# Transformer block with top-k indexed attention, convolution branch and gated feed-forward network

A Trainium2 kernel in Tile, and a series of changes to it. Each change is traced through the code, then its result is given.

The kernel projects the modulated input as fp16 high and low parts on TensorE, scores keys for query blocks 2 to 15, and narrows a per-row threshold in `topk` by counting on ScalarE and VectorE. `conv` computes the convolution branch into `m_d`, while `attention` walks the blocks in `ORDER`, and `mix` combines both branches and stores `h2_d`. The feed-forward part forms each blocked product with seven multiplications, fed by `prep_w` and `prep_h` from rings of slots (`raws`, `sums`, `temps`, `prods`, `outs`). Python generators interleave these jobs in the traced code; Tile derives the waits for tile accesses and gives a slot at a tile's first write. If `flags` finds an unexpected count, the `tc.If` branch repeats the selection exactly with `general_topk`.

## The inputs

The reference program's inputs, by name, type and shape:

~~~text
x: float32 [1, 2048, 1024]
c: float32 [1, 1024]
w_ada: float32 [1, 1024, 6144]
b_ada: float32 [1, 6144]
w_in: float32 [1, 1024, 2472]
conv_w: float32 [1, 3, 512]
attn_norm_g: float32 [1, 512]
conv_norm_g: float32 [1, 512]
w_out: float32 [1, 1024, 1024]
ln1_g: float32 [1, 1024]
ln1_b: float32 [1, 1024]
w_gate: float32 [1, 1024, 2816]
w_up: float32 [1, 1024, 2816]
w_down: float32 [1, 2816, 1024]
ln2_g: float32 [1, 1024]
ln2_b: float32 [1, 1024]
~~~

## The kernel

This version passes the check below. Parts that the changes do not touch are left out, as marked.

~~~python
import math
from contextlib import ExitStack
from itertools import chain
from statistics import NormalDist
import numpy as np
import concourse.bass as bass
import concourse.tile as tile
from concourse import mybir
from concourse._compat import with_exitstack
F32 = mybir.dt.float32
F16 = mybir.dt.float16
BF16 = mybir.dt.bfloat16
I32 = mybir.dt.int32
AF = mybir.ActivationFunctionType
ALU = mybir.AluOpType
AX = mybir.AxisListType
PSUM = bass.MemoryType.PSUM
DRAM = bass.MemoryType.DRAM
P = 128
D = 1024
S = 2048
NB = S // P
KT = D // P
NCH = 4
CH = 512
H = 8
DH = 64
IH = 8
ID = 32
TOPK = 256
DFF = 2816
NF = DFF // P
NP = NF // 2
G1N = 424
ALPHA = 2.0 ** 0.25
EPS = 1e-5
NEG = -1e30
WS = 64.0
SS2 = 2.0 ** 80
WI_SCALE = float(np.float32(IH ** -0.5 * ID ** -0.5)) * SS2
FIRST, MOREX = 7, 9
XB, BB = 5, 3
RAW0, XR, WRB = 8, 3, 3
HNEXT = 3
PULL = 20
TGT = 252.0
NITER = 8
CLIP = 0.04
PROBE = 2
DVE_SHARE = 0.42
GROUPS = [(2, 3, 4, 5), (6, 7, 8), (9, 10)]
LATE = [(11, 12, 13), (14, 15)]
ORDER = [2, 4, 7, 0, 10, 1, 9, 3, 8, 5, 6, 11, 13, 12, 15, 14]
EARLY_ATT = (3, 3, 0)
KEEP, LAG, LB, MB, PB, EARLY, MXP = 3, 2, 2, 4, 5, 1, 400
MIXR = [0, 1, 2, 3]
TAIL = 10
FILL = [4, 2]
HM = (1, 2, 6, 5, 7, 3, 4)
H1V = (7, 5, 6)
H1G = (1, 3, 2)
LASTG = [(10, 1)]
C_ID = 0
C_BLK = 128
C_MASK = 256
C_ROPE_C = 384
C_ROPE_S = C_ROPE_C + NB * 16
C_Z = C_ROPE_S + NB * 16
C_SL = C_Z + NB
C_N = C_SL + NB
C_EXP = C_N + NB
C_IOTA = C_EXP + NB
C_DELTA = C_IOTA + 8
C_END = C_DELTA + 8
# ... lines 75 to 99 left out
def bits():
    return np.broadcast_to((1 << np.arange(30, -1, -1)).astype(np.int32), (P, 31)).copy()
def ties():
    return np.broadcast_to(-(np.arange(S) + 1).astype(np.float16), (P, S)).copy()
def rsqrt(V, pool, dst, src, eps):
    n = dst.shape[1]
    v = pool.tile([P, n], F32, tag=f"rv{n}", name="rv", bufs=2)
    y = pool.tile([P, n], F32, tag=f"ry{n}", name="ry", bufs=2)
    a = pool.tile([P, n], F32, tag=f"rw{n}", name="rw", bufs=2)
    i = pool.tile([P, n], I32, tag=f"ri{n}", name="ri", bufs=2)
    V.tensor_scalar(v, src, eps, None, op0=ALU.add)
    V.tensor_scalar(i, v.bitcast(I32), 1, None, op0=ALU.logical_shift_right)
    V.tensor_scalar(y.bitcast(I32), i, -1.0, float(0x5F3759DF), op0=ALU.mult, op1=ALU.add)
    V.tensor_scalar(v, v, -0.5, None, op0=ALU.mult)
    for k in range(3):
        V.tensor_tensor(a, y, y, op=ALU.mult)
        V.tensor_tensor(a, a, v, op=ALU.mult)
        V.scalar_tensor_tensor(dst if k == 2 else y, a, 1.5, y, op0=ALU.add, op1=ALU.mult)
@with_exitstack
def body(ctx: ExitStack, tc: tile.TileContext, A, out, force=False):
    nc = tc.nc
    V, S_, G, T = nc.vector, nc.scalar, nc.gpsimd, nc.tensor
    dma = nc.sync.dma_start
    def dram(name, shape, dt):
        pool = ctx.enter_context(tc.tile_pool(name="d_" + name, bufs=1, space=DRAM))
        return pool.tile(shape, dt, name=name)
    qi_d = [dram(f"qi_d{b}", [P, IH * P], F16) for b in range(NB)]
    q_d = [dram(f"q_d{b}", [P, H * P], F16) for b in range(NB)]
    u_d = [dram(f"u_d{b}", [P, (b + 1) * P], BF16) for b in range(2, NB)]
    s_d = [dram(f"s_d{b}", [P, (b + 1) * P], F32) for b in range(2, NB)]
    m_d = [dram(f"m_d{c}", [P, 4, 4, 2, P], F16) for c in range(NCH)]
    xn_d = [dram(f"xn_d{b}", [P, D], F32) for b in range(NB)]
    h2_d = [dram(f"h2_d{b}", [P, KT * P], F32) for b in range(NB)]
    t_d = {m: dram(f"t_d{m}", [P, 2, 4, CH], F16) for m in HM[3:]}
    t1_d = {m: dram(f"t1_d{m}", [P, 2, 4, CH], F16) for m in HM}
    g_d2 = [{m: dram(f"gg_d{g}_{m}", [P, 4, NP, 2, P], F16) for m in HM} for g in range(2)]
    cp = ctx.enter_context(tc.tile_pool(name="cp", bufs=1))
    attn = ctx.enter_context(ExitStack())
    kp = attn.enter_context(tc.tile_pool(name="kp", bufs=1))
    ct = kp.tile([P, C_END], F32, name="ct")
    ident = ct[:, C_ID:C_ID + P]
    ident16 = cp.tile([P, P], F16, name="ident16")
    ones = cp.tile([P, P], F32, name="ones")
    G.memset(ones, 1.0)
    epst = cp.tile([P, 1], F32, name="epst")
    G.memset(epst, EPS)
    epsw = cp.tile([P, 1], F32, name="epsw")
    G.memset(epsw, EPS * WS * WS)
    pp = cp.tile([P, 92], F32, name="pp")
# ... lines 149 to 151 left out
    sc2e = cp.tile([P, KT], F32, name="sc2e")
    sh2e = cp.tile([P, KT], F32, name="sh2e")
    g_d = [dram(f"g_d{i}", [P, D], F32) for i in range(2)]
    k1T = kp.tile([P, S], F16, name="k1T")
    k2T = kp.tile([72, S], F16, name="k2T")
    vst = kp.tile([P, NB, 129], F16, name="vst")
    flag = kp.tile([P, NB], F32, name="flag")
    hpa = attn.enter_context(tc.tile_pool(reuse_waits="tile", name="hpa", bufs=1))
    sa = kp.tile([P, KT], F32, name="sa")
    sb = kp.tile([P, KT], F32, name="sb")
    front = ExitStack()
    hp = front.enter_context(tc.tile_pool(reuse_waits="tile", name="hp", bufs=1))
    psf = front.enter_context(tc.tile_pool(reuse_waits="tile", name="psf", bufs=1, space=PSUM))
    scoring = ExitStack()
    psx = scoring.enter_context(tc.tile_pool(reuse_waits="tile", name="psx", bufs=1, space=PSUM, side="right"))
    ca = cp.tile([P, KT], F32, name="ca")
    def bank():
        return psf.tile([P, CH], F32, tag="b", name="b", bufs=BB)
    def tbank():
        return psf.tile([P, 1024], F16, tag="b", name="tb", bufs=BB)
    p1 = ExitStack()
    wp = p1.enter_context(tc.tile_pool(name="wp", bufs=1))
    start = ExitStack()
    rp0 = start.enter_context(tc.tile_pool(name="rp0", bufs=1, side="right"))
    def raw(n, name):
        return rp0.tile([P, n], F32, tag="raw", name=name, bufs=RAW0)
    def split_w(dst_hi, dst_lo, w):
        S_.activation(dst_hi, w, AF.Copy, scale=WS)
        V.scalar_tensor_tensor(dst_lo, w, WS, dst_hi, op0=ALU.mult, op1=ALU.subtract)
    w1h = wp.tile([P, KT, G1N], F16, name="w1h")
    w1l = wp.tile([P, KT, G1N], F16, name="w1l")
    def load_w1(ks):
        for k in ks:
            r = raw(G1N, f"w1r{k}")
            dma(r, A["w1"][k * P:(k + 1) * P, 0:G1N])
            split_w(w1h[:, k], w1l[:, k], r)
    th = wp.tile([P, KT], F32, name="th")
# ... lines 189 to 193 left out
    def ada_acc(j, q):
        acc = rp0.tile([P, 2 * P], F32, tag="ada", name=f"ada{j}{q}", bufs=2)
        cs = slice(j * D + q * 2 * P, j * D + (q + 1) * 2 * P)
        for h in range(2):
            w = rp0.tile([P, 4, 2 * P], F32, tag="wa", name=f"wa{j}{q}_{h}", bufs=8)
# ... lines 199 to 206 left out
    def ada_col(ps, acc, j, k0, n, dst, plus):
        for k in range(n):
            T.matmul(ps[:, k:k + 1], acc[:, k * P:(k + 1) * P], ones[:, 0:1], start=True, stop=True)
        V.scalar_tensor_tensor(dst, ps[:, 0:n], plus, b_ada[:, j * KT + k0:j * KT + k0 + n], op0=ALU.add, op1=ALU.add)
    def ada_rest():
        for j in (3, 4, 2, 5):
            for hh in range(2):
                cs = slice(j * D + hh * CH, j * D + (hh + 1) * CH)
                acc = vp.tile([P, CH], F32, tag="ada", name=f"ada{j}{hh}", bufs=1)
                for kt in range(KT):
                    w = vp.tile([P, CH], F32, tag="cr", name="wa", bufs=3)
# ... lines 218 to 228 left out
                else:
                    bb = vp.tile([P, CH], F32, tag="cr", name=f"adab{j}{hh}", bufs=3)
# ... lines 231 to 235 left out
    mod1 = [wp.tile([P, 2, 2], F32, name=f"mod1{q}") for q in range(4)]
    def modulate(r, k, E):
        sh, sc = (mod1[k // 2][:, j, k % 2:k % 2 + 1] for j in range(2))
        if E is S_:
            S_.activation(r, r, AF.Identity, scale=sc, bias=sh)
        else:
            E.tensor_scalar(r, r, sc, sh, op0=ALU.mult, op1=ALU.add)
    def new_h(c):
        return [(hpa if c < 2 else hp).tile([P, KT, CH], F16, tag=f"{x}{c}", name=f"{x}{c}", bufs=1) for x in ("hi", "lo")]
    def make_h(c):
        hi, lo = new_h(c)
        for k in range(KT):
            r = wp.tile([P, CH], F32, tag="xr", name=f"xr{c}_{k}", bufs=XR)
# ... lines 249 to 253 left out
    i1 = kp.tile([P, P], BF16, name="i1")
    i4 = i1.unsqueeze(1).broadcast_to([P, 4, P])
    u01 = kp.tile([P, P], BF16, name="u01")
    hts = [new_h(0), new_h(1)]
    first = {b: bank() if b < BB else psx.tile([P, CH], F32, tag="x", name=f"first{b}", bufs=XB) for b in range(FIRST)}
    def take_mod(q):
        pa = psx.tile([P, CH], F32, tag="x", name=f"pa{q}", bufs=XB)
        for j in range(2):
            acc = ada_acc(j, q)
            with tc.high_priority(offset=300):
                ada_col(pa[:, 2 * j:2 * j + 2], acc, j, 2 * q, 2, mod1[q][:, j], float(j))
    def take_x(c, q):
        hi, lo = hts[c]
        for k in (2 * q, 2 * q + 1):
            r = raw(CH, f"xr{c}_{k}")
            dma(r, A["xT"][k * P:(k + 1) * P, c * CH:(c + 1) * CH])
            modulate(r, k, S_ if c else V)
            S_.activation(hi[:, k], r, AF.Copy)
            G.tensor_tensor(lo[:, k], r, hi[:, k], op=ALU.subtract)
# ... lines 273 to 288 left out
    G.tensor_copy(u01, ct[:, C_MASK:C_MASK + P])
    def project(ps, hi, lo, tsl, wh, wl, wsl):
        n = 0
        for k in range(KT):
            for a, b in ((hi, wh), (hi, wl), (lo, wh)):
                T.matmul(ps, a[:, k, tsl], b[:, k, wsl], start=n == 0, stop=n == 3 * KT - 1)
                n += 1
    start.close()
    tks = ExitStack()
    tk = tks.enter_context(tc.tile_pool(name="tk", bufs=1, side="right", reuse_waits="tile"))
    tb_ = scoring.enter_context(tc.tile_pool(name="tb_", bufs=1, side="right", reuse_waits="tile"))
    tie = tb_.tile([P, S], F16, name="tie")
    dma(tie, A["ties"])
    kiT = tb_.tile([P, S], F16, name="kiT")
    wis = tb_.tile([P, NB, IH], F32, name="wis")
    def rope(E, pool, t16, nh, b):
        cosb = ct[:, C_ROPE_C + b * 16:C_ROPE_C + (b + 1) * 16].unsqueeze(1).broadcast_to([P, nh, 16])
        sinb = ct[:, C_ROPE_S + b * 16:C_ROPE_S + (b + 1) * 16].unsqueeze(1).broadcast_to([P, nh, 16])
        ra = pool.tile([P, 10, 16], F32, tag="ra", name="ra", bufs=2)[:, 0:nh]
        rb = pool.tile([P, 10, 16], F32, tag="rb", name="rb", bufs=2)[:, 0:nh]
# ... lines 309 to 312 left out
    def proj1(b):
# ... lines 314 to 320 left out
        t1 = wp.tile([P, G1N], F32, tag="t1", name=f"t1_{b}", bufs=2)
        S_.activation(t1, ps[:, 0:G1N], AF.Copy, scale=1.0 / WS)
        R = t1[:, 0:320].rearrange("p (h d) -> p h d", d=32)
        rope(V, wp, R[:, :, 0:16], 10, b)
        V.tensor_scalar(wis[:, b], t1[:, 416:424], WI_SCALE, None, op0=ALU.mult)
        ks = wp.tile([P, 328], F16, tag="ks", name=f"ks{b}", bufs=2)
# ... lines 327 to 348 left out
        qs = wp.tile([P, IH, 4, ID], F16, tag="qs", name=f"qs{b}", bufs=2)
# ... lines 350 to 354 left out
    def put_qT(pool, qs, dst, name):
        tq = tbank()
        for h in range(IH):
            T.transpose(tq[:, h * P:(h + 1) * P], qs[:, h], ident16)
        qT = pool.tile([P, IH, P], F16, tag="qT", name=name, bufs=1)
        S_.activation(qT.rearrange("p h t -> p (h t)"), tq, AF.Copy)
        dma(dst, qT)
    def projq(b, hi, lo):
# ... lines 363 to 365 left out
        t2 = qp.tile([P, H, DH], F32, tag="t2", name=f"t2_{b}", bufs=2)
        S_.activation(t2, ps.rearrange("p (h d) -> p h d", d=DH), AF.Copy, scale=1.0 / WS)
        rope(V, qp, t2[:, :, 0:16], 8, b)
        qs = qp.tile([P, H, 2, DH], F16, tag="qs", name=f"qq{b}", bufs=2)
# ... lines 370 to 373 left out
    def get_qT(b):
        qT = tb_.tile([P, IH, P], F16, tag="qTr", name=f"qTr{b}", bufs=2)
        dma(qT.rearrange("p h t -> p (h t)"), qi_d[b])
        return qT
    def relu_of(b, h, k0, n, qT, tag, bufs):
        r = tb_.tile([P, 1024], F32, tag=tag, name=tag, bufs=bufs)
        for i in range(0, n, CH):
            ps = psx.tile([P, CH], F32, tag="x", name="xs", bufs=XB)
# ... lines 382 to 385 left out
    def weighted(b, sc, k0, n, qT):
        for h in range(IH):
            r = relu_of(b, h, k0, n, qT, "r", 3)
            prev = sc[:, k0:k0 + n] if h else tie[:, k0:k0 + n]
            V.scalar_tensor_tensor(sc[:, k0:k0 + n], r[:, 0:n], wis[:, b, h:h + 1], prev, op0=ALU.mult, op1=ALU.add)
            yield
    def topk(blocks, scs):
        nb = len(blocks)
        b0 = blocks[0]
        def sm(name, k=1):
            return tk.tile([P, k, nb], F32, tag=f"{name}", name=f"{name}{b0}", bufs=2)
        def cst(c):
            return ct[:, c + b0:c + b0 + nb]
        st6 = tk.tile([P, nb, 6], F32, tag="st6", name=f"st6_{b0}")
        mv = tk.tile([P, nb, 2], F32, tag="mv", name=f"mv_{b0}")
        for i in range(nb):
            m = 2 * TOPK if blocks[i] >= 4 else TOPK
            head = tk.tile([P, 2 * TOPK], F32, tag="sp", name="head")[:, 0:m]
# ... lines 404 to 406 left out
            yield
        mu, sd = sm("mu")[:, 0], sm("sd")[:, 0]
        rsqrt(V, tk, sd, mv[:, :, 1], 1e-30)
        V.scalar_tensor_tensor(sd, sd, SS2, mv[:, :, 1], op0=ALU.mult, op1=ALU.mult)
        V.tensor_scalar(mu, mv[:, :, 0], SS2, None, op0=ALU.mult)
        tcur = sm("tc", 2)
        ends = tk.tile([P, 2, 2, nb], F32, tag="ends", name=f"ends{b0}", bufs=2)
        lo, hi = ends[:, 0], ends[:, 1]
        a, f = sm("a")[:, 0], sm("f")[:, 0]
        which, upper = sm("which", 2), sm("upper", 2)
        cd, ca2 = sm("cd")[:, 0], sm("ca2")[:, 0]
        t = tcur[:, 0]
        cnt = tcur[:, 1]
        V.tensor_tensor(a, sd, cst(C_Z), op=ALU.mult)
        V.tensor_tensor(t, a, mu, op=ALU.add)
        V.scalar_tensor_tensor(lo[:, 0], sd, -6.0, mu, op0=ALU.mult, op1=ALU.add)
        V.scalar_tensor_tensor(hi[:, 0], sd, 8.0, mu, op0=ALU.mult, op1=ALU.add)
        zero, below = sm("zero")[:, 0], sm("below")[:, 0]
        n2 = int(sum(b + 1 for b in blocks) / nb * P * (1 - DVE_SHARE)) // 64 * 64
        big_at, tgt = TOPK - n2 / 2.0, TGT - n2 / 2.0
        V.tensor_scalar(lo[:, 1], cst(C_N), -n2 / 2.0, None, op0=ALU.add)
        V.memset(hi[:, 1], -n2 / 2.0)
        G.memset(zero, 0.0)
        G.memset(below, -2100.0)
        G.memset(upper[:, 0], 0.0)
        G.memset(upper[:, 1], 1.0)
        dd = sm("dd", 2)
        yield
        for it in range(NITER):
            for i, b in enumerate(blocks):
                n = (b + 1) * P
                n1 = n - n2
                j1 = tk.tile([P, 1024], BF16, tag="j1", name="j1", bufs=1)
                j2 = tk.tile([P, 1216], BF16, tag="j2", name="j2", bufs=1)
                S_.activation(j2[:, 0:n2], scs[i][:, n1:n], AF.Sign, bias=t[:, i:i + 1],
                              scale=-1.0, accum_out=ca2[:, i:i + 1])
                V.tensor_scalar(j1[:, 0:n1], scs[i][:, 0:n1], t[:, i:i + 1], None,
                                op0=ALU.is_ge, op1=ALU.add, accum_out=cd[:, i:i + 1])
                yield
            V.scalar_tensor_tensor(cnt, ca2, -0.5, cd, op0=ALU.mult, op1=ALU.add)
            V.scalar_tensor_tensor(which, tcur[:, 1:2].broadcast_to([P, 2, nb]), big_at, upper,
                                   op0=ALU.is_ge, op1=ALU.not_equal)
            V.copy_predicated(ends, which.bitcast(I32).unsqueeze(2).broadcast_to([P, 2, 2, nb]),
                              tcur.unsqueeze(1).broadcast_to([P, 2, 2, nb]))
            if it == NITER - 1:
                break
            V.tensor_tensor(dd, hi, lo, op=ALU.subtract)
            d = dd[:, 0]
            if it == 0:
                V.scalar_tensor_tensor(a, cnt, -tgt, sd, op0=ALU.add, op1=ALU.mult)
                V.tensor_tensor(a, a, cst(C_SL), op=ALU.mult)
                V.tensor_tensor(a, a, t, op=ALU.add)
# ... lines 459 to 476 left out
        r, thr, m8 = sm("rk")[:, 0], sm("thr")[:, 0], tk.tile([P, nb, 8], F32, tag="m8", name=f"m8{b0}")
        ri = tk.tile([P, nb], I32, tag="ri_", name=f"ri{b0}")
        V.tensor_scalar(ri, hi[:, 1], n2 / 2.0 + 0.25, None, op0=ALU.add)
        V.tensor_scalar(r, ri, -1.0, float(TOPK), op0=ALU.mult, op1=ALU.add)
        for i, b in enumerate(blocks):
            n = (b + 1) * P
            sp = tk.tile([P, S], F32, tag="sp", name="sp", bufs=1)
# ... lines 484 to 487 left out
            pick = tk.tile([P, 8], F32, tag="pick", name="pick")
# ... lines 489 to 491 left out
            u = tk.tile([P, S], BF16, tag="u", name="u", bufs=1)
# ... lines 493 to 499 left out
    def scores():
# ... lines 501 to 505 left out
        qts = {}
        def ahead(i):
            if i < len(parts) and parts[i][1] not in qts:
                qts[parts[i][1]] = get_qT(parts[i][1])
# ... lines 510 to 522 left out
        for i, (gi, b, k0, n) in enumerate(parts):
            if gi != cur and gi < early:
# ... lines 525 to 528 left out
                big_t = tb_.tile([P, sum(x + 1 for x in groups[gi]) * P], F32, tag=f"sc{gi % 2}", name=f"sc{gi}")
                col = 0
                scs = []
            if k0 == 0:
# ... lines 533 to 536 left out
                else:
                    sc = tb_.tile([P, S], F32, tag="scl", name=f"scl{b}", bufs=1)[:, 0:(b + 1) * P]
# ... lines 539 to 553 left out
    def late_topk(pool):
        for blocks in LATE:
            big_t = pool.tile([P, max(sum(x + 1 for x in g) for g in LATE) * P], F32, tag="scb", name=f"scb{blocks[0]}")
            scs, col = [], 0
            for b in blocks:
                scs.append(big_t[:, col:col + (b + 1) * P])
                col += (b + 1) * P
                dma(scs[-1], s_d[b - 2])
            yield from topk(blocks, scs)
            settled.update(blocks)
            yield
# ... lines 565 to 592 left out
    wqp = p4.enter_context(tc.tile_pool(name="wqp", bufs=1, side="right", reuse_waits="tile"))
    wqh = wqp.tile([P, KT, 512], F16, name="wqh")
    wql = wqp.tile([P, KT, 512], F16, name="wql")
    def load_wq():
        for k in range(KT):
            r = wp.tile([P, CH], F32, tag="xr", name=f"wqr{k}", bufs=XR)
            dma(r, A["w1"][k * P:(k + 1) * P, G1N:936])
            split_w(wqh[:, k], wql[:, k], r)
    for b in range(FIRST, MOREX):
        if b == 8:
            hts.append(make_h(2))
        first[b] = psx.tile([P, CH], F32, tag="x", name=f"first{b}", bufs=XB)
# ... lines 605 to 612 left out
    wca = p2.enter_context(tc.tile_pool(name="wca", bufs=1, reuse_waits="tile"))
    def load_wc(t, pool, raw_):
        a = pool.tile([P, KT, 384], F16, tag="wch", name=f"wch{t}")
        b = pool.tile([P, KT, 384], F16, tag="wcl", name=f"wcl{t}")
# ... lines 617 to 622 left out
    qp = p3.enter_context(tc.tile_pool(name="qp", reuse_waits="tile", bufs=1))
    wcs = []
    for i in run_jobs([projq(b, *hts[b // 4]) for b in range(NB)]):
        if i == 4:
            wcs.append(load_wc(0, wca, lambda: qp.tile([P, CH], F32, tag="qr", name="qr", bufs=3)))
    p3.close()
    p4.close()
    vp = p2.enter_context(tc.tile_pool(name="vp", reuse_waits="tile", bufs=1))
    halo = vp.tile([P, 4, 2], F32, name="halo")
    G.memset(halo, 0.0)
    def cv(name, dt=F32, n=CH):
        return vp.tile([P, n], dt, tag=name, name=name, bufs=2)
    def conv(c, t, hi, lo, wh, wl):
# ... lines 636 to 660 left out
        pv = bank()
        T.matmul(pv, ct[:, C_BLK:C_BLK + P], g, start=True, stop=True)
        S_.activation(g, pv, AF.Ln, bias=epst)
        S_.activation(g, g, AF.Exp, scale=-0.5)
        V.tensor_tensor(y, y, g, op=ALU.mult)
        m = vp.tile([P, 4, 2, P], F16, tag="m", name="m", bufs=2)
        y4 = y.rearrange("p (a t) -> p a t", t=P)
        S_.activation(m[:, :, 0], y4, AF.Copy)
        V.tensor_tensor(m[:, :, 1], y4, m[:, :, 0], op=ALU.subtract)
        dma(m_d[c][:, :, t], m)
    class Ring:
        def __init__(self, tag, shape, dt):
            self.tag, self.shape, self.dt, self.slots, self.i = tag, shape, dt, [], 0
        def add(self, pool, n):
            self.i = len(self.slots)
            self.slots += [(pool, n)] * n
        def drop(self, pool):
            self.slots = [x for x in self.slots if x[0] is not pool]
            self.i = 0
        def __call__(self, name):
            pool, n = self.slots[self.i % len(self.slots)]
            self.i += 1
            return pool.tile(self.shape, self.dt, tag=self.tag, name=name, bufs=n)
    def root(pool, dst, src, scale, eps):
        n = dst.shape[1]
        v, y, a = (pool.tile([P, n], F32, tag=f"r{x}{n}", name=f"r{x}", bufs=2) for x in "vyw")
# ... lines 687 to 696 left out
    mixed = set()
    begun = [False]
    def out_weights(pool):
        for x, tag in ((0, "hi"), (1, "lo")):
            for i in range(2):
                wo[x].append(hpa.tile([P, 4, D], F16, tag=f"{tag}{i}", name=f"wo{tag}{i}", bufs=1))
        g1b = pool.tile([P, D], F32, name="g1b")
        dma(g1b, g_d[0])
        V.tensor_tensor(sa, ln1g, sc2e, op=ALU.mult)
        V.tensor_tensor(sb, ln1b, sc2e, op=ALU.mult)
        V.tensor_tensor(sb, sb, sh2e, op=ALU.add)
        for k in range(KT):
            for hh in range(2):
                ns = slice(hh * CH, (hh + 1) * CH)
                r = pool.tile([P, CH], F32, tag="wr", name="wr", bufs=WRB)
                dma(r, A["w_out"][k * P:(k + 1) * P, ns])
                V.scalar_tensor_tensor(r, r, nrmg[:, k:k + 1], g1b[:, ns], op0=ALU.mult, op1=ALU.mult)
                split_w(wo[0][k // 4][:, k % 4, ns], wo[1][k // 4][:, k % 4, ns], r)
            yield
    def attention(pool=None, background=None, at_block=None, at_end=None):
# ... lines 717 to 719 left out
        qsts, q2s, uas = Ring("qst", [P, H, P], F16), Ring("q2", [72, H, P], F16), Ring("ua", [P, S], BF16)
        if pool is not None:
            for r in (qsts, q2s, uas):
                r.add(pool, 2)
        def open_aq():
            aq[0] = aw.enter_context(tc.tile_pool(name="aq", reuse_waits="tile", bufs=1))
            if look:
                for r in (qsts, q2s, uas):
                    r.add(aq[0], look)
        psm = at.enter_context(tc.tile_pool(name="psm", reuse_waits="tile", bufs=1, space=PSUM, side="right"))
        def mbank():
            return psm.tile([P, CH], F32, tag="m", name="m", bufs=MB)
# ... lines 732 to 745 left out
        def maxima(b, qst, q2, u):
            n_all = (b + 1) * P
            nck = (n_all + 511) // 512
            mp = sp[0].tile([P, H, 4], F32, tag="mp", name=f"mp{b}", bufs=2)
            for h in range(H):
                for j in range(nck):
# ... lines 752 to 754 left out
                    jk = sp[0].tile([P, CH], BF16, tag="jk", name="jk", bufs=1)
# ... lines 756 to 758 left out
            mx = sp[0].tile([P, 72], F32, tag="mx", name=f"mx{b}", bufs=2)
# ... lines 760 to 766 left out
            pc = sp[0].tile([P, P], F32, tag="pc", name=f"pc{b}", bufs=1)
# ... lines 768 to 771 left out
        def weigh(b, kt, qst, q2, u):
            ksl = slice(kt * P, (kt + 1) * P)
            parts = []
            for g in range(2):
                hs = slice(g * 4, g * 4 + 4)
                pl_ = psa.tile([P, CH], F32, tag="l", name="l", bufs=LB)
                T.matmul(pl_, k1T[:, ksl], qst[:, hs], start=True, stop=False)
                T.matmul(pl_, u[:, ksl], i4, start=False, stop=False)
                T.matmul(pl_, k2T[:, ksl], q2[:, hs], start=False, stop=True)
                p32 = aq[0].tile([P, CH], F32, tag="p32", name="p32", bufs=pb_)
                ph = aq[0].tile([P, CH], F16, tag="ph", name="ph", bufs=2 * lag + 2)
                pr = aq[0].tile([P, CH], F16, tag="pr", name="pr", bufs=2 * lag + 2)
                S_.activation(p32, pl_, AF.Exp, scale=DH ** -0.5)
                S_.activation(ph, p32, AF.Copy)
                for i in range(0, CH, CH // 2):
                    G.tensor_tensor(pr[:, i:i + CH // 2], p32[:, i:i + CH // 2], ph[:, i:i + CH // 2], op=ALU.subtract)
                parts.append((ph, pr))
            return parts
        def values(b, kt, po, *parts):
            for h in range(H):
                g, hh = h // 4, h % 4
                ph, pr = parts[g]
                o = po[:, g, hh * 65:hh * 65 + 65]
                lhs = ph[:, hh * P:(hh + 1) * P]
                T.matmul(o, lhs, vst[:, kt, 64:129], start=kt == 0 and hh == 0, stop=False)
                T.matmul(o[:, 0:64], lhs, vst[:, kt, 0:64], start=False, stop=False)
                T.matmul(o, pr[:, hh * P:(hh + 1) * P], vst[:, kt, 64:129], start=False, stop=kt == b and hh == 3)
        def finish(b, po):
            ov = aq[0].tile([P, 2, 4, 65], F32, tag="ov", name=f"ov{b}", bufs=two)
            S_.activation(ov, po[:, :, 0:260].rearrange("p g (h d) -> p g h d", d=65), AF.Copy)
            o3 = ov.rearrange("p g h d -> p (g h) d")
            sq = aq[0].tile([P, H, DH], F32, tag="asq", name=f"asq{b}", bufs=1)
            V.tensor_tensor(sq, o3[:, :, 0:64], o3[:, :, 0:64], op=ALU.mult)
            ms = ap.tile([P, 2, H], F32, tag="ms", name=f"ms{b}", bufs=2)
# ... lines 806 to 809 left out
            on = ap.tile([P, H, DH], F32, tag="on", name=f"on{b}", bufs=three)
            V.tensor_tensor(on, o3[:, :, 0:64], ms[:, 0].unsqueeze(2).broadcast_to([P, H, DH]), op=ALU.mult)
            return on
        def mix(b, on, x, mc):
# ... lines 814 to 817 left out
            ah = ap.tile([P, 4, P], F16, tag="ah", name=f"ah{b}", bufs=two)
            al = ap.tile([P, 4, P], F16, tag="al", name=f"al{b}", bufs=two)
# ... lines 820 to 823 left out
            z = ap.tile([P, D], F32, tag="z", name=f"z{b}", bufs=1)
            st = ap.tile([P, 2, 6], F32, tag="st", name=f"st{b}", bufs=2)
# ... lines 826 to 839 left out
            mv = ap.tile([P, 2], F32, tag="mv", name=f"mvl{b}", bufs=2)
            V.bn_aggr(mv, st.rearrange("p a b -> p (a b)"))
            rs = ap.tile([P, 1], F32, tag="rs", name=f"rs{b}", bufs=2)
# ... lines 843 to 847 left out
            h2 = ap.tile([P, KT, P], F32, tag="h2", name=f"h2_{b}", bufs=1)
# ... lines 849 to 858 left out
            mixed.add(b)
            yield
        MIXN = 15
        def urgent(job, n):
            with tc.high_priority(offset=MXP):
                advance(job, n)
        def advance(job, n):
            while n > 0 and job[0] is not None:
                try:
                    next(job[0])
# ... lines 869 to 874 left out
        def peak(p):
            if p < NB:
                b = ORDER[p]
                while background is not None and any(b in g for g in LATE) and b not in settled:
                    next(background)
                held[p] = loads(b)
                peaks[p] = [maxima(b, *held[p]), H * ((b + 4) // 4) + 1]
# ... lines 882 to 889 left out
        ap = at.enter_context(tc.tile_pool(name="ap", reuse_waits="tile", bufs=1))
        psa = at.enter_context(tc.tile_pool(name="psa", reuse_waits="tile", bufs=1, space=PSUM))
# ... lines 892 to 898 left out
        for i in range(len(steps) + lag):
            if i < len(steps):
                p, b, kt = steps[i]
                left = b - kt
                if kt == 0:
# ... lines 904 to 910 left out
                    mc = ap.tile([P, 4, 2, P], F16, tag="mc", name=f"mc{b}", bufs=keep)
                    dma(mc, m_d[b // 4][:, b % 4])
                    x = ap.tile([P, D], F32, tag="x", name=f"x{b}", bufs=keep)
# ... lines 914 to 916 left out
            if i >= lag:
                pp_, pb, pk = steps[i - lag]
                if pk == 0:
                    po = psa.tile([P, 2, CH], F32, tag="o", name=f"o{pb}", bufs=1)
# ... lines 921 to 946 left out
        for _ in range(FILL[0]):
            next(fill, None)
        advance(mixes[0], TAIL)
        for _ in range(FILL[1]):
            next(fill, None)
        advance(mixes[0], 999)
        for _ in fill:
            pass
        at.close()
    H1PARTS = [i for i in (1, 0, 3, 2) if ORDER[-1] % 4 != i]
# ... lines 957 to 985 left out
    RIGHT = (1, 7, 5, 6, 2, 4, 3)
    MATS = ("wg", "wu")
    def raw_w(mat, p, r, hh):
        t = raws(f"{mat}{p}_{r}{hh}")
        dma(t, A[mat][2 * p + r][:, hh * CH:(hh + 1) * CH])
        return t
    BLOCKS = ((0, 0), (0, 1), (1, 0), (1, 1))
    def prep_w(p, W, ops=HM, first=BLOCKS, then={}):
        R, Y = {}, {}
        def load(r, hh):
            for mat in MATS:
                R[mat, r, hh] = raw_w(mat, p, r, hh)
        for rh in first:
            load(*rh)
        yield
        for m in HM:
            if m in then:
                load(*then[m])
            for mat in MATS:
                if m == 6 and len(ops) > 1:
                    Y[mat] = sums(f"y{mat}{p}")
                elif m not in ops:
                    continue
                x = left(G, [R.get((mat, *rh)) for rh in BLOCKS], Y.get(mat), m)
                if m in ops:
                    W[mat, m] = w = wring(f"w{mat}{p}_{m}")
                    split_w(w[:, 0], w[:, 1], x)
            yield
    HT = [{}, {}]
    def prep_h(grp, parts=range(4)):
        for i in parts:
            while not {grp * 8 + i, grp * 8 + 4 + i} <= mixed:
                yield
            begun[0] = True
            b = []
            for k in range(2):
                for t in range(2):
                    x = raws(f"hr{grp}{i}{t}{k}")
                    dma(x, h2_d[grp * 8 + t * 4 + i][:, k * CH:(k + 1) * CH])
                    b.append(x)
            y = sums(f"yh{grp}{i}")
            for m in RIGHT:
                x = right(V if grp and m in H1V else G, b, y, m)
                kept = HT[grp].get(m)
                if kept is None:
                    o = outs(f"ht{grp}{i}_{m}").rearrange("p a x t -> p (a x t)").rearrange("p (x n) -> p x n", x=2)
                    hi, lo = o[:, 0], o[:, 1]
                else:
                    hi, lo = (kept[:, z, i].rearrange("p k t -> p (k t)") for z in range(2))
                S_.activation(hi, x, AF.Copy)
                (G if grp and m in H1G else V).tensor_tensor(lo, x, hi, op=ALU.subtract)
                begun[0] = m != RIGHT[-1]
                if kept is None:
                    dma((t1_d if grp else t_d)[m][:, :, i], o)
                yield
    def held_h(pool, grp, ms):
        for m in ms:
            HT[grp][m] = pool.tile([P, 2, 4, 4, P], F16, name=f"h{grp}_{m}")
# ... lines 1044 to 1046 left out
    def after_late():
        yield from late[0]
        while fe[0] is None:
            yield
        yield from prep_w(0, W0, (1, 2, 6, 5), ((0, 1), (0, 0), (1, 0)), {6: (1, 1)})
        yield from prep_h(0)
    def at_block(p):
        if p == NB - 3:
# ... lines 1055 to 1057 left out
            fe[0] = ff.enter_context(tc.tile_pool(name="fe", bufs=1, side="right", reuse_waits="tile"))
# ... lines 1059 to 1061 left out
            pool = early_h[0].enter_context(tc.tile_pool(name="feh", bufs=1, side="right", reuse_waits="tile"))
            held_h(pool, 0, HM[:3])
    def multiply(ps, w, h):
        n = 0
        for k in range(4):
            for x, y in ((0, 0), (0, 1), (1, 0)):
                T.matmul(ps, w[:, x, k * P:(k + 1) * P], h[:, y, :, k], start=n == 0, stop=n == 11)
                n += 1
    def gated(dst, y, x, gate=None):
        if x == 0:
            S_.activation(dst, y, AF.Tanh, scale=0.5 / WS)
            V.scalar_tensor_tensor(dst, dst, 1.0, y, op0=ALU.add, op1=ALU.mult)
        else:
            V.scalar_tensor_tensor(dst, dst if gate is None else gate, 0.5 / WS / WS, y, op0=ALU.mult, op1=ALU.mult)
    def hidden1(bank_, W, h, u, v, g11, space, later=False):
        for m in HM[:4]:
            for x, mat in enumerate(MATS):
# ... lines 1079 to 1093 left out
    def put_g(p, grp, m, x):
        o = outs(f"go{grp}{p}_{m}")
        x4 = x.rearrange("p (a t) -> p a t", t=P)
        S_.activation(o[:, :, 0], x4, AF.Copy)
        (V if (p, grp) in LASTG else G).tensor_tensor(o[:, :, 1], x4, o[:, :, 0], op=ALU.subtract)
        dma(g_d2[grp][m][:, :, p], o)
# ... lines 1100 to 1129 left out
    def head(bank_):
        yield from hidden1(bank_, W0, HT[0], heads["u"], heads["v"], heads["g"],
                           lambda k, x: heads["c"][x] if k == "c" else heads["v"][x], True)
    fi = cp.tile([1, 1], I32, name="fi")
    few_s = ff.enter_context(ExitStack())
    def unsettled(bank_):
        for _ in ahead:
            pass
        while begun[0]:
            next(other)
        heads["u"] = [temps(f"u{x}") for x in range(2)]
        heads["g"] = prods("g11")
        held_h(early_h[0].enter_context(tc.tile_pool(name="fel", bufs=1, side="right", reuse_waits="tile")), 0, HM[3:])
        few = few_s.enter_context(tc.tile_pool(name="few", bufs=1, side="right", reuse_waits="tile"))
        heads["v"] = [few.tile([P, CH], F32, name=f"v{x}") for x in range(2)]
        wring.add(few, 4)
        for m in HM[3:]:
            dma(HT[0][m].rearrange("p x a k t -> p (x a k t)"), t_d[m].rearrange("p x a n -> p (x a n)"))
        for _ in prep_w(0, W0, (7, 3), ((0, 0), (1, 0), (1, 1)), {3: (0, 1)}):
            pass
        heads["c"] = heads["g"], sums("c11")
        return flags(bank_)
    def flags(bank_):
        fl = cp.tile([P, 1], F32, name="fl")
        fx = cp.tile([P, NB - 2], F32, name="fx")
        V.tensor_tensor(fx, flag[:, 2:], ct[:, C_EXP + 2:C_EXP + NB], op=ALU.not_equal)
        V.tensor_reduce(fl, fx, axis=AX.X, op=ALU.add)
        pf = bank_()
        T.matmul(pf[0:1, 0:1], fl, ones[:, 0:1], start=True, stop=True)
        V.tensor_scalar(fi, pf[0:1, 0:1], 1.0 if force else 0.0, 1.0, op0=ALU.add, op1=ALU.min)
        yield from head(bank_)
    prev = None
    ada = ada_rest()
    for t in range(4):
        for c in range(NCH):
            if c == 1 and t < 3:
                wcs.append(load_wc(t + 1, wca if t % 2 else vp, lambda: vp.tile([P, CH], F32, tag="cr", name="cr", bufs=3)))
            g = conv(c, t, *hts[c], *wcs[t])
            for j in range(3):
                if (t, c, j) == EARLY_ATT:
                    pull(100000)
                    scoring.close()
                    a0 = tks.enter_context(tc.tile_pool(name="a0", bufs=1, side="right", reuse_waits="tile"))
                    tc_ = tks.enter_context(tc.tile_pool(name="tc_", bufs=1, side="right", reuse_waits="tile"))
                    late[0] = late_topk(tc_)
                    ahead = after_late()
                    other = prep_h(1, H1PARTS)
                    att = attention(a0, chain(ahead, other), at_block, unsettled)
                    next(att)
                    weights = out_weights(a0)
                    for _ in weights:
                        pass
                next(g)
                if j == 0 and prev is not None:
                    for _ in prev:
                        pass
# ... lines 1186 to 1188 left out
    for _ in prev:
        pass
    for _ in ada:
        pass
    p2.close()
    front.close()
    for _ in att:
        pass
    for _ in other:
        pass
    rv = nc.values_load(fi[0:1, 0:1], min_val=0, max_val=1)
    with tc.If(rv > 0):
        general_topk(tc, A, s_d, u_d)
        for _ in attention():
            pass
        for _ in prep_h(0):
            pass
        for _ in prep_h(1, H1PARTS):
            pass
        with tc.tile_pool(name="ps2", bufs=1, space=PSUM) as ps2:
            for _ in head(lambda: ps2.tile([P, CH], F32, tag="f", name="f", bufs=4)):
                pass
    attn.close()
    psb = ctx.enter_context(tc.tile_pool(name="psb", reuse_waits="tile", bufs=1, space=PSUM))
    def fbank():
        return psb.tile([P, CH], F32, tag="f", name="f", bufs=8)
    hid = ExitStack()
    fp = hid.enter_context(tc.tile_pool(name="fp", reuse_waits="tile", bufs=1))
    held_h(fp, 1, HM)
    for r, n in ((wring, 2), (raws, 2), (sums, 2), (temps, 6), (prods, 4), (outs, 4)):
        r.add(fp, n)
    for m in HM:
        for i in H1PARTS:
            dma(HT[1][m][:, :, i].rearrange("p x k t -> p x (k t)"), t1_d[m][:, :, i])
    for _ in prep_w(0, W0, (4,), ((1, 1),)):
        pass
    Ws = W0
    wd_tiles = {}
    def wd_slots(R):
        for n in range(24):
            yield R.tile([P, 2, CH], F16, name=f"wdr{n}")
# ... lines 1230 to 1234 left out
        while True:
            yield fo[0].tile([P, 2, CH], F16, name=f"wdo{n}")
            n += 1
    def prep_wd():
        R = ff.enter_context(tc.tile_pool(name="fw", bufs=1, side="right", reuse_waits="tile"))
        gpool[0] = R
        slots = wd_slots(R)
        for p in range(NP):
            b = []
            for r in range(2):
                for hh in range(2):
                    x = raws(f"wd{p}_{r}{hh}")
                    dma(x, A["wd"][2 * p + r][:, hh * CH:(hh + 1) * CH])
                    b.append(x)
            y = sums(f"yd{p}")
            for m in RIGHT:
                x = right(G, b, y, m)
                w = next(slots)
                split_w(w[:, 0], w[:, 1], x)
                wd_tiles[m, p] = w
                yield p
# ... lines 1256 to 1259 left out
    second = prep_h(1, [i for i in range(4) if i not in H1PARTS])
    for p in range(NP):
# ... lines 1262 to 1287 left out
        if p == 0:
            few_s.close()
            fq = hid.enter_context(tc.tile_pool(name="fq", reuse_waits="tile", bufs=1))
# ... lines 1291 to 1298 left out
    fo[0] = ctx.enter_context(tc.tile_pool(name="fo", reuse_waits="tile", bufs=1))
    def load_rows():
        for name, src, scale in (("l1g", A["ln1_g"], ALPHA * WS), ("l1b", A["ln1_b"], ALPHA * WS), ("l2g", A["ln2_g"], None),
                                 ("l2b", A["ln2_b"], None), ("g2b", g_d[1], None)):
            rows[name] = []
            for hh in range(2):
                t_ = prods("l1g0") if (name, hh) == ("l1g", 0) else fo[0].tile([P, CH], F32, name=f"{name}{hh}")
# ... lines 1306 to 1309 left out
    def second_norm(b, z, st):
        mv = fo[0].tile([P, 2], F32, tag="mv", name=f"fmv{b}", bufs=2)
        V.bn_aggr(mv, st.rearrange("p a b -> p (a b)"))
        rs = fo[0].tile([P, 1], F32, tag="rs", name=f"frs{b}", bufs=2)
        nm = fo[0].tile([P, 1], F32, tag="nm", name=f"fnm{b}", bufs=2)
# ... lines 1315 to 1330 left out
    def residual(b, hh):
        x = sums(f"x{b}{hh}")
        dma(x, xn_d[b][:, hh * CH:(hh + 1) * CH])
        G.tensor_tensor(x, x, rows["l1g"][hh], op=ALU.mult)
        G.tensor_tensor(x, x, rows["l1b"][hh], op=ALU.add)
        return x
    PIECES = ((0, 4), (4, 8), (8, 11))
    def down(q, m, ps, p0, p1_):
        g = gpool[0].tile([P, 4, 2, P], F16, tag="gi", name=f"gi{q}_{m}{p0}", bufs=4)[:, 0:p1_ - p0]
# ... lines 1340 to 1346 left out
    for q in range(8):
# ... lines 1348 to 1357 left out
        sts = [fo[0].tile([P, 2, 6], F32, tag="st6", name=f"fst{b}", bufs=3) for b in blocks]
        for m in HM:
# ... lines 1360 to 1378 left out
            if k is not None:
# ... lines 1380 to 1385 left out
                else:
                    E = V if (q, m) == (7, 3) else G
# ... lines 1388 to 1392 left out
def general_topk(tc, A, s_d, u_d):
    nc = tc.nc
    V, G, dma = nc.vector, nc.gpsimd, nc.sync.dma_start
    with tc.tile_pool(name="gp", bufs=1) as gp:
        bt = gp.tile([P, 31], I32, name="bt", bufs=1)
        dma(bt, A["bits"])
        for b in range(2, NB):
            n = (b + 1) * P
            s = gp.tile([P, S], F32, tag="s", name=f"gs{b}")[:, 0:n]
            dma(s, s_d[b - 2])
            cur = gp.tile([P, 1], I32, tag="cur", name=f"cur{b}")
            cand = gp.tile([P, 1], I32, tag="cand", name=f"cand{b}")
            cnt = gp.tile([P, 1], F32, tag="cnt", name=f"cnt{b}")
            ok = gp.tile([P, 1], F32, tag="ok", name=f"ok{b}")
            j = gp.tile([P, S], F32, tag="j", name=f"gj{b}")[:, 0:n]
            V.tensor_scalar(j, s, 0.0, None, op0=ALU.is_ge, op1=ALU.add, accum_out=cnt)
            V.memset(cur, -1)
            V.memset(cand, 0)
            V.tensor_scalar(ok, cnt, float(TOPK), None, op0=ALU.is_ge)
            V.copy_predicated(cur, ok.bitcast(I32), cand)
            for i in range(31):
                V.tensor_tensor(cand, cur, bt[:, i:i + 1], op=ALU.bitwise_xor)
                V.tensor_scalar(j, s, cand.bitcast(F32), None, op0=ALU.is_ge, op1=ALU.add, accum_out=cnt)
                V.tensor_scalar(ok, cnt, float(TOPK), None, op0=ALU.is_ge)
                V.copy_predicated(cur, ok.bitcast(I32), cand)
            thr = cur.bitcast(F32)
            gt = gp.tile([P, S], F32, tag="gt", name=f"gt{b}")[:, 0:n]
            eq = gp.tile([P, S], F32, tag="eq", name=f"eq{b}")[:, 0:n]
            V.tensor_scalar(gt, s, thr, None, op0=ALU.is_gt, op1=ALU.add, accum_out=cnt)
            V.tensor_scalar(ok, cnt, -1.0, float(TOPK), op0=ALU.mult, op1=ALU.add)
            V.tensor_scalar(eq, s, thr, None, op0=ALU.is_equal)
            V.tensor_tensor_scan(j, eq, eq, 0.0, op0=ALU.add, op1=ALU.bypass)
            V.scalar_tensor_tensor(j, j, ok, eq, op0=ALU.is_le, op1=ALU.mult)
            V.tensor_tensor(j, j, gt, op=ALU.add)
            u = gp.tile([P, S], BF16, tag="u", name=f"gu{b}")[:, 0:n]
            V.tensor_scalar(u, j, -NEG, NEG, op0=ALU.mult, op1=ALU.add)
            dma(u_d[b - 2], u)
_INS = ["x", "c", "w_ada", "b_ada", "w_in", "conv_w", "attn_norm_g", "conv_norm_g", "w_out", "ln1_g", "ln1_b",
# ... lines 1431 to 1435 left out
    def col(t):
        return t.reshape(-1, P).T
    def tiles(w):
        return w[0].reshape(KT, P, NF, P).transpose(2, 1, 0, 3).reshape(NF, P, D)
# ... lines 1440 to 1450 left out
def kernel(**inputs):
# ... lines 1452 to 1455 left out
    A = {n: nc.dram_tensor("in_" + n, a.shape, mybir.dt.from_np(a.dtype), kind="ExternalInput").ap()
         for n, a in arrays.items()}
    out = nc.dram_tensor("out_x", (S, D), F32, kind="ExternalOutput").ap()
# ... lines 1459 to 1463 left out
~~~

## The check

Each version is built for the chip and then run in the instruction-level simulator with its race detector on. The run must end, and the outputs must be finite and agree with the reference within bounds. A version can fail by a data race (a PSUM bank conflict among them), a semaphore race, a deadlock, NaN or inf, wrong values, a read of memory that it has not written, or a refusal by the build. The simulator fills memory that was never written with NaN and refuses most reads of bytes that still belong to an earlier tile. Tile gives a tile its slot at its first write; tiles of one tag take their slots in the order in which the code first writes them, while other ready work may be reordered; a deadlock over slots is found when the kernel is built.

## Change 1, to the kernel above

This one passes the check and is taken as given; a later change starts from it.

~~~diff
--- before.py
+++ after.py
@@ -1,6 +1,5 @@
 import math
 from contextlib import ExitStack
-from itertools import chain
 from statistics import NormalDist
 import numpy as np
 import concourse.bass as bass
@@ -131,7 +130,6 @@
     xn_d = [dram(f"xn_d{b}", [P, D], F32) for b in range(NB)]
     h2_d = [dram(f"h2_d{b}", [P, KT * P], F32) for b in range(NB)]
     t_d = {m: dram(f"t_d{m}", [P, 2, 4, CH], F16) for m in HM[3:]}
-    t1_d = {m: dram(f"t1_d{m}", [P, 2, 4, CH], F16) for m in HM}
     g_d2 = [{m: dram(f"gg_d{g}_{m}", [P, 4, NP, 2, P], F16) for m in HM} for g in range(2)]
     cp = ctx.enter_context(tc.tile_pool(name="cp", bufs=1))
     attn = ctx.enter_context(ExitStack())
@@ -694,8 +692,6 @@
         V.tensor_tensor(a, a, v, op=ALU.mult)
         V.scalar_tensor_tensor(dst, a, 1.5, y, op0=ALU.add, op1=ALU.mult)
     wo = [], []
-    mixed = set()
-    begun = [False]
     def out_weights(pool):
         for x, tag in ((0, "hi"), (1, "lo")):
             for i in range(2):
@@ -710,7 +706,11 @@
                 ns = slice(hh * CH, (hh + 1) * CH)
                 r = pool.tile([P, CH], F32, tag="wr", name="wr", bufs=WRB)
                 dma(r, A["w_out"][k * P:(k + 1) * P, ns])
-                V.scalar_tensor_tensor(r, r, nrmg[:, k:k + 1], g1b[:, ns], op0=ALU.mult, op1=ALU.mult)
+                if k % 2:
+                    G.tensor_scalar(r, r, nrmg[:, k:k + 1], 0.0, op0=ALU.mult, op1=ALU.add)
+                    G.tensor_tensor(r, r, g1b[:, ns], op=ALU.mult)
+                else:
+                    V.scalar_tensor_tensor(r, r, nrmg[:, k:k + 1], g1b[:, ns], op0=ALU.mult, op1=ALU.mult)
                 split_w(wo[0][k // 4][:, k % 4, ns], wo[1][k // 4][:, k % 4, ns], r)
             yield
     def attention(pool=None, background=None, at_block=None, at_end=None):
@@ -783,8 +783,7 @@
                 pr = aq[0].tile([P, CH], F16, tag="pr", name="pr", bufs=2 * lag + 2)
                 S_.activation(p32, pl_, AF.Exp, scale=DH ** -0.5)
                 S_.activation(ph, p32, AF.Copy)
-                for i in range(0, CH, CH // 2):
-                    G.tensor_tensor(pr[:, i:i + CH // 2], p32[:, i:i + CH // 2], ph[:, i:i + CH // 2], op=ALU.subtract)
+                G.tensor_tensor(pr, p32, ph, op=ALU.subtract)
                 parts.append((ph, pr))
             return parts
         def values(b, kt, po, *parts):
@@ -856,7 +855,6 @@
                                   bias=sb[:, kk:kk + 1])
                 yield
             dma(h2_d[b], h2.rearrange("p k t -> p (k t)"))
-            mixed.add(b)
             yield
         MIXN = 15
         def urgent(job, n):
@@ -953,7 +951,6 @@
         for _ in fill:
             pass
         at.close()
-    H1PARTS = [i for i in (1, 0, 3, 2) if ORDER[-1] % 4 != i]
     late = [None]
     ff = ctx.enter_context(ExitStack())
     wring = Ring("w", [P, 2, CH], F16)
@@ -1012,11 +1009,8 @@
                     split_w(w[:, 0], w[:, 1], x)
             yield
     HT = [{}, {}]
-    def prep_h(grp, parts=range(4)):
-        for i in parts:
-            while not {grp * 8 + i, grp * 8 + 4 + i} <= mixed:
-                yield
-            begun[0] = True
+    def prep_h(grp):
+        for i in range(4):
             b = []
             for k in range(2):
                 for t in range(2):
@@ -1034,9 +1028,8 @@
                     hi, lo = (kept[:, z, i].rearrange("p k t -> p (k t)") for z in range(2))
                 S_.activation(hi, x, AF.Copy)
                 (G if grp and m in H1G else V).tensor_tensor(lo, x, hi, op=ALU.subtract)
-                begun[0] = m != RIGHT[-1]
                 if kept is None:
-                    dma((t1_d if grp else t_d)[m][:, :, i], o)
+                    dma(t_d[m][:, :, i], o)
                 yield
     def held_h(pool, grp, ms):
         for m in ms:
@@ -1135,8 +1128,6 @@
     def unsettled(bank_):
         for _ in ahead:
             pass
-        while begun[0]:
-            next(other)
         heads["u"] = [temps(f"u{x}") for x in range(2)]
         heads["g"] = prods("g11")
         held_h(early_h[0].enter_context(tc.tile_pool(name="fel", bufs=1, side="right", reuse_waits="tile")), 0, HM[3:])
@@ -1155,7 +1146,8 @@
         V.tensor_tensor(fx, flag[:, 2:], ct[:, C_EXP + 2:C_EXP + NB], op=ALU.not_equal)
         V.tensor_reduce(fl, fx, axis=AX.X, op=ALU.add)
         pf = bank_()
-        T.matmul(pf[0:1, 0:1], fl, ones[:, 0:1], start=True, stop=True)
+        G.memset(sc2e[:, 0:1], 1.0)
+        T.matmul(pf[0:1, 0:1], fl, sc2e[:, 0:1], start=True, stop=True)
         V.tensor_scalar(fi, pf[0:1, 0:1], 1.0 if force else 0.0, 1.0, op0=ALU.add, op1=ALU.min)
         yield from head(bank_)
     prev = None
@@ -1173,8 +1165,7 @@
                     tc_ = tks.enter_context(tc.tile_pool(name="tc_", bufs=1, side="right", reuse_waits="tile"))
                     late[0] = late_topk(tc_)
                     ahead = after_late()
-                    other = prep_h(1, H1PARTS)
-                    att = attention(a0, chain(ahead, other), at_block, unsettled)
+                    att = attention(a0, ahead, at_block, unsettled)
                     next(att)
                     weights = out_weights(a0)
                     for _ in weights:
@@ -1194,16 +1185,12 @@
     front.close()
     for _ in att:
         pass
-    for _ in other:
-        pass
     rv = nc.values_load(fi[0:1, 0:1], min_val=0, max_val=1)
     with tc.If(rv > 0):
         general_topk(tc, A, s_d, u_d)
         for _ in attention():
             pass
         for _ in prep_h(0):
-            pass
-        for _ in prep_h(1, H1PARTS):
             pass
         with tc.tile_pool(name="ps2", bufs=1, space=PSUM) as ps2:
             for _ in head(lambda: ps2.tile([P, CH], F32, tag="f", name="f", bufs=4)):
@@ -1217,9 +1204,6 @@
     held_h(fp, 1, HM)
     for r, n in ((wring, 2), (raws, 2), (sums, 2), (temps, 6), (prods, 4), (outs, 4)):
         r.add(fp, n)
-    for m in HM:
-        for i in H1PARTS:
-            dma(HT[1][m][:, :, i].rearrange("p x k t -> p x (k t)"), t1_d[m][:, :, i])
     for _ in prep_w(0, W0, (4,), ((1, 1),)):
         pass
     Ws = W0
@@ -1257,7 +1241,7 @@
     fo = [None]
     gpool = [None]
     pwd = prep_wd()
-    second = prep_h(1, [i for i in range(4) if i not in H1PARTS])
+    second = prep_h(1)
     for p in range(NP):
         nxt = {}
         pw = prep_w(p + 1, nxt) if p + 1 < NP else iter(())
~~~

## Change 2, on top of change 1

~~~diff
--- before.py
+++ after.py
@@ -37,16 +37,17 @@
 WS = 64.0
 SS2 = 2.0 ** 80
 WI_SCALE = float(np.float32(IH ** -0.5 * ID ** -0.5)) * SS2
-FIRST, MOREX = 7, 9
-XB, BB = 5, 3
+FIRST, MOREX = 6, 9
+XB, BB = 4, 3
 RAW0, XR, WRB = 8, 3, 3
 HNEXT = 3
 PULL = 20
 TGT = 252.0
-NITER = 8
+NITER = 9
 CLIP = 0.04
 PROBE = 2
 DVE_SHARE = 0.42
+NPOOLS = [0] * 6 + [1] * 2 + [2] * 8
 GROUPS = [(2, 3, 4, 5), (6, 7, 8), (9, 10)]
 LATE = [(11, 12, 13), (14, 15)]
 ORDER = [2, 4, 7, 0, 10, 1, 9, 3, 8, 5, 6, 11, 13, 12, 15, 14]
@@ -706,11 +707,7 @@
                 ns = slice(hh * CH, (hh + 1) * CH)
                 r = pool.tile([P, CH], F32, tag="wr", name="wr", bufs=WRB)
                 dma(r, A["w_out"][k * P:(k + 1) * P, ns])
-                if k % 2:
-                    G.tensor_scalar(r, r, nrmg[:, k:k + 1], 0.0, op0=ALU.mult, op1=ALU.add)
-                    G.tensor_tensor(r, r, g1b[:, ns], op=ALU.mult)
-                else:
-                    V.scalar_tensor_tensor(r, r, nrmg[:, k:k + 1], g1b[:, ns], op0=ALU.mult, op1=ALU.mult)
+                V.scalar_tensor_tensor(r, r, nrmg[:, k:k + 1], g1b[:, ns], op0=ALU.mult, op1=ALU.mult)
                 split_w(wo[0][k // 4][:, k % 4, ns], wo[1][k // 4][:, k % 4, ns], r)
             yield
     def attention(pool=None, background=None, at_block=None, at_end=None):
@@ -783,7 +780,8 @@
                 pr = aq[0].tile([P, CH], F16, tag="pr", name="pr", bufs=2 * lag + 2)
                 S_.activation(p32, pl_, AF.Exp, scale=DH ** -0.5)
                 S_.activation(ph, p32, AF.Copy)
-                G.tensor_tensor(pr, p32, ph, op=ALU.subtract)
+                for i in range(0, CH, CH // 2):
+                    G.tensor_tensor(pr[:, i:i + CH // 2], p32[:, i:i + CH // 2], ph[:, i:i + CH // 2], op=ALU.subtract)
                 parts.append((ph, pr))
             return parts
         def values(b, kt, po, *parts):
@@ -1146,8 +1144,7 @@
         V.tensor_tensor(fx, flag[:, 2:], ct[:, C_EXP + 2:C_EXP + NB], op=ALU.not_equal)
         V.tensor_reduce(fl, fx, axis=AX.X, op=ALU.add)
         pf = bank_()
-        G.memset(sc2e[:, 0:1], 1.0)
-        T.matmul(pf[0:1, 0:1], fl, sc2e[:, 0:1], start=True, stop=True)
+        T.matmul(pf[0:1, 0:1], fl, ones[:, 0:1], start=True, stop=True)
         V.tensor_scalar(fi, pf[0:1, 0:1], 1.0 if force else 0.0, 1.0, op0=ALU.add, op1=ALU.min)
         yield from head(bank_)
     prev = None
~~~

The change lowers `FIRST` and `XB` by one, raises `NITER` to 9, adds `NPOOLS`, and restores the Vector `w_out` scaling, the halved `pr` subtraction and `ones` in the flag matmul. Two things are to be checked: whether four `psx` slots suffice for the held `first` tiles and each `pa` tile, and whether `lo`, `hi` and `tcur` stay valid through the added `topk` iteration.

With `BB` at 3, `first` takes blocks 0 to 2 from `bank()` and blocks 3, 4 and 5 from `psx`: three tiles of tag "x". `take_mod` needs one `pa` at a time, which makes four, equal to `XB`. A `pa` is released once `ada_col` has written its columns into `mod1`, and those reads wait for no `first` tile, so its slot comes free again for a later tile of the tag. Blocks 6 to 8 follow in `range(FIRST, MOREX)`; slots return when `proj1` copies a finished bank into `t1`, which lies in `wp`. The two tags take 3 + 4 of the eight PSUM banks.

`tcur` and `ends` are taken once per `topk` call, before `for it in range(NITER):`, so a ninth trip rewrites the same tiles in place. `copy_predicated` moves threshold and count together: `lo` keeps a count of at least `big_at`, `hi` a count below it, and their difference never becomes zero. The trip with `it` = 8 leaves through `break` after that copy, so `hi[:, 1]` is current when `ri` reads it.

Verdict: it passes the check.

Result: the version passed the check.

## Change 3, on top of change 2

~~~diff
--- before.py
+++ after.py
@@ -37,17 +37,16 @@
 WS = 64.0
 SS2 = 2.0 ** 80
 WI_SCALE = float(np.float32(IH ** -0.5 * ID ** -0.5)) * SS2
-FIRST, MOREX = 6, 9
-XB, BB = 4, 3
+FIRST, MOREX = 7, 9
+XB, BB = 5, 3
 RAW0, XR, WRB = 8, 3, 3
 HNEXT = 3
 PULL = 20
 TGT = 252.0
-NITER = 9
+NITER = 8
 CLIP = 0.04
 PROBE = 2
 DVE_SHARE = 0.42
-NPOOLS = [0] * 6 + [1] * 2 + [2] * 8
 GROUPS = [(2, 3, 4, 5), (6, 7, 8), (9, 10)]
 LATE = [(11, 12, 13), (14, 15)]
 ORDER = [2, 4, 7, 0, 10, 1, 9, 3, 8, 5, 6, 11, 13, 12, 15, 14]
@@ -661,12 +660,12 @@
         T.matmul(pv, ct[:, C_BLK:C_BLK + P], g, start=True, stop=True)
         S_.activation(g, pv, AF.Ln, bias=epst)
         S_.activation(g, g, AF.Exp, scale=-0.5)
-        V.tensor_tensor(y, y, g, op=ALU.mult)
+        G.tensor_tensor(y, y, g, op=ALU.mult)
         m = vp.tile([P, 4, 2, P], F16, tag="m", name="m", bufs=2)
         y4 = y.rearrange("p (a t) -> p a t", t=P)
         S_.activation(m[:, :, 0], y4, AF.Copy)
-        V.tensor_tensor(m[:, :, 1], y4, m[:, :, 0], op=ALU.subtract)
-        dma(m_d[c][:, :, t], m)
+        G.tensor_tensor(m[:, :, 1], y4, m[:, :, 0], op=ALU.subtract)
+        G.dma_start(m_d[c][:, :, t], m)
     class Ring:
         def __init__(self, tag, shape, dt):
             self.tag, self.shape, self.dt, self.slots, self.i = tag, shape, dt, [], 0
~~~

The change restores `FIRST`, `XB` and `NITER` to 7, 5 and 8, removes `NPOOLS`, and moves the final multiply, the low-part subtraction and the `m_d` store in `conv` to GpSimd. Two things are to be checked: whether `y` and `g` lie in SBUF wherever GpSimd touches them, and whether each `mc` load and each reuse of an `m` slot waits for the `G.dma_start` store.

`g` is the moving operand of `T.matmul(pv, ct[:, C_BLK:C_BLK + P], g, ...)`, and TensorE takes its operands from SBUF. The lines that make `y` are left out; `cv`, the helper printed just above `conv`, draws from `vp`, which is opened without `space=`, and `m` is a `vp` tile too. The Trainium skill (PSUM — Partial Sum Buffer) bars GpSimd from PSUM, but the PSUM tile here, `pv`, is read by ScalarE's `AF.Ln` alone. The subtraction reads `y` and the high half of `m` after the ScalarE copy, an order that Tile derives from the accesses.

The store keeps its place in the traced code and changes the engine that issues it; `m` and `m_d` are both F16, so nothing is cast. The Trainium skill (DMA: Bandwidth & Descriptors) says that sharing a queue does not order a later DMA's read behind an earlier DMA's write, and that waiting on the completion semaphore does. `m_d` tiles come from `dram`, a Tile pool, so `dma(mc, m_d[b // 4][:, b % 4])`, which spans all four `t`, waits for four stores. Tag "m" has two slots; the third `m` waits until every accessor of the first, its store included, is done.

Verdict: it passes the check.

Result: the version passed the check.

## Change 4, on top of change 2

~~~diff
--- before.py
+++ after.py
@@ -37,17 +37,16 @@
 WS = 64.0
 SS2 = 2.0 ** 80
 WI_SCALE = float(np.float32(IH ** -0.5 * ID ** -0.5)) * SS2
-FIRST, MOREX = 6, 9
-XB, BB = 4, 3
+FIRST, MOREX = 7, 9
+XB, BB = 5, 3
 RAW0, XR, WRB = 8, 3, 3
 HNEXT = 3
 PULL = 20
 TGT = 252.0
-NITER = 9
+NITER = 8
 CLIP = 0.04
 PROBE = 2
 DVE_SHARE = 0.42
-NPOOLS = [0] * 6 + [1] * 2 + [2] * 8
 GROUPS = [(2, 3, 4, 5), (6, 7, 8), (9, 10)]
 LATE = [(11, 12, 13), (14, 15)]
 ORDER = [2, 4, 7, 0, 10, 1, 9, 3, 8, 5, 6, 11, 13, 12, 15, 14]
@@ -408,11 +407,9 @@
         rsqrt(V, tk, sd, mv[:, :, 1], 1e-30)
         V.scalar_tensor_tensor(sd, sd, SS2, mv[:, :, 1], op0=ALU.mult, op1=ALU.mult)
         V.tensor_scalar(mu, mv[:, :, 0], SS2, None, op0=ALU.mult)
-        tcur = sm("tc", 2)
-        ends = tk.tile([P, 2, 2, nb], F32, tag="ends", name=f"ends{b0}", bufs=2)
-        lo, hi = ends[:, 0], ends[:, 1]
+        tcur, lo, hi = sm("tc", 2), sm("lo", 2), sm("hi", 2)
         a, f = sm("a")[:, 0], sm("f")[:, 0]
-        which, upper = sm("which", 2), sm("upper", 2)
+        big, nbig = sm("big"), sm("nbig")
         cd, ca2 = sm("cd")[:, 0], sm("ca2")[:, 0]
         t = tcur[:, 0]
         cnt = tcur[:, 1]
@@ -427,8 +424,6 @@
         V.memset(hi[:, 1], -n2 / 2.0)
         G.memset(zero, 0.0)
         G.memset(below, -2100.0)
-        G.memset(upper[:, 0], 0.0)
-        G.memset(upper[:, 1], 1.0)
         dd = sm("dd", 2)
         yield
         for it in range(NITER):
@@ -443,10 +438,10 @@
                                 op0=ALU.is_ge, op1=ALU.add, accum_out=cd[:, i:i + 1])
                 yield
             V.scalar_tensor_tensor(cnt, ca2, -0.5, cd, op0=ALU.mult, op1=ALU.add)
-            V.scalar_tensor_tensor(which, tcur[:, 1:2].broadcast_to([P, 2, nb]), big_at, upper,
-                                   op0=ALU.is_ge, op1=ALU.not_equal)
-            V.copy_predicated(ends, which.bitcast(I32).unsqueeze(2).broadcast_to([P, 2, 2, nb]),
-                              tcur.unsqueeze(1).broadcast_to([P, 2, 2, nb]))
+            V.tensor_scalar(big[:, 0], cnt, big_at, None, op0=ALU.is_ge)
+            V.tensor_scalar(nbig[:, 0], cnt, big_at, None, op0=ALU.is_lt)
+            V.copy_predicated(lo, big.bitcast(I32).broadcast_to([P, 2, nb]), tcur)
+            V.copy_predicated(hi, nbig.bitcast(I32).broadcast_to([P, 2, nb]), tcur)
             if it == NITER - 1:
                 break
             V.tensor_tensor(dd, hi, lo, op=ALU.subtract)
~~~

The change restores `FIRST`, `XB` and `NITER`, removes `NPOOLS`, and splits `ends` in `topk` into `lo` and `hi`, each updated by its own predicated copy under `big` or `nbig`. Two things are to be checked: whether the broadcast masks update threshold and count of exactly one end per column, and whether the `lo` and `hi` tiles keep their slots until their last read, `hi[:, 1]` into `ri` included.

`big[:, 0]` holds `cnt >= big_at` and `nbig[:, 0]` holds `cnt < big_at`. For a finite count exactly one is 1.0, whose I32 bits are nonzero, and the other is 0. The starting version's `which` had the same two rows: row 0 compared the test with 0, row 1 with 1. `broadcast_to([P, 2, nb])` repeats a mask over row 0, the threshold, and row 1, the count, so both rows of `tcur` enter one end. No line writes `tcur` between the two copies. All four rows of `lo` and `hi` are filled before the loop, so an unselected element keeps a written value.

`sm` allocates `lo` and `hi` with `bufs=2` under tags of their own, once per `topk` call. A slot is released after all accessors of its tile, and the read of `hi[:, 1]` into `ri` is one of them. The next call uses the second slot; a third waits for that release, as it did for `ends`, which also had `bufs=2`. `dd` still subtracts two `[P, 2, nb]` tiles.

Verdict: it passes the check.

Result: the version passed the check.
